# A change to a kernel

A Trainium2 kernel in raw Bass. Each change is traced through the code before it is run; then its result is given, and at the end why.

## The inputs

From the reference program:

~~~python
D_MODEL = 1024
BATCH = 1
SEQ = 256
DEPTH = 2
CHUNK = 64
Q_BLOCK = 128
EPS = 1e-6
ML_HEADS = 4
ML_HD = 256
ML_W = ML_HEADS * ML_HD
ML_CONV = 4
GLA_HEADS = 4
GLA_DK = 64
GLA_DV = 128
GLA_WK = GLA_HEADS * GLA_DK
GLA_W = GLA_HEADS * GLA_DV
GLA_RANK = 16
GLA_TAU = 16.0
DSA_HEADS = 4
DSA_HD = 128
DSA_W = DSA_HEADS * DSA_HD
IDX_HEADS = 8
IDX_DIM = 64
TOPK_MAX = 256
REL_BUCKETS = 32
REL_MAX_DIST = 128
D_MIX = ML_W + GLA_W + DSA_W
COLUMN_LAYOUT = (
    ('ml_q', ML_W), ('ml_k', ML_W), ('ml_v', ML_W), ('ml_o', ML_W), ('ml_z', ML_W),
    ('ml_i', ML_HEADS), ('ml_f', ML_HEADS),
    ('gla_q', GLA_WK), ('gla_k', GLA_WK), ('gla_v', GLA_W), ('gla_a', GLA_RANK), ('gla_r', GLA_W),
    ('dsa_q', DSA_W), ('dsa_k', DSA_W), ('dsa_v', DSA_W), ('dsa_z', DSA_W),
    ('idx_q', IDX_HEADS * IDX_DIM), ('idx_k', IDX_DIM), ('idx_w', IDX_HEADS),
)
N_IN = sum(width for _, width in COLUMN_LAYOUT)
DEPTH_2 = 1
D_FF = 2816
A_HEADS = 8
A_HEAD_DIM = 64
def setup_inputs(seed=0):
    out = dict(first_inputs(seed))
    for name, value in second_inputs(seed + 1).items():
        if name != "x":
            out[name + "_2"] = value
    return out
def setup_inputs(seed=0):
    import zlib
    import numpy as np
    out = dict(_drawn_inputs(seed))
    spreads = {}
    factors = {'ml_conv_b': 6.504,
     'ml_b_i': 64.0,
     'ml_norm_g': 4.247,
     'gla_b_a': 8.0,
     'gla_norm_g': 6.184,
     'dsa_q_g': 8.0,
     'dsa_k_g': 8.0,
     'rel_bias': 3.843,
     'ffn1_norm_2': 3.202,
     'mix_norm_2': 3.166,
     'gmlp_ln_g_2': 8.0,
     'gmlp_ln_b_2': 51.002,
     'gmlp_b_s_2': 4.285,
     'b_gate_2': 8.0,
     'ffn2_norm_2': 3.488}
    for name, (base, spread) in spreads.items():
        noise = np.random.default_rng([zlib.crc32(name.encode()), seed]).standard_normal(out[name].shape)
        drawn = base * np.exp(spread * noise) if base else spread * noise
        out[name] = jnp.asarray(drawn.astype(out[name].dtype))
    for name, factor in factors.items():
        out[name] = (out[name] * factor).astype(out[name].dtype)
    return out
~~~

## The kernel

This version passes the check below. Parts that the changes do not touch are left out, as marked.

~~~python
from contextlib import ExitStack
import numpy as np
import concourse.bass as bass
from concourse import mybir
F32 = mybir.dt.float32
F32R = mybir.dt.float32r
I32 = mybir.dt.int32
ALU = mybir.AluOpType
ACT = mybir.ActivationFunctionType
AX_X = mybir.AxisListType.X
P = 128
D = 1024
T = 256
KT = D // P
LAYERS = 2
EPS = 1e-6
RAW = 5
RING = 5
SLOT = 1024
R_IK, R_IQ, R_DQ, R_DK, R_GQ, R_GK, R_GV, R_DV = 1, 2, 6, 8, 10, 12, 14, 16
R_MQ, R_MV, R_DZ, R_GR, R_MO, R_MZ, R_END = 18, 34, 38, 42, 46, 54, 62
DQ_SLOT = 6
MQ_SLOT = 26
GATED = R_END - R_DZ
IN_SLOTS, OUT_SLOTS = 74, 16
EARLY, M_EARLY = 6, 8
# ... lines 27 to 29 left out
FFN_TILES = 2816 // P
FFN_SLOTS = 3 * FFN_TILES
MIX_IN_SLOTS, GATE_SLOTS, BRANCH_SLOTS, MIX_OUT_SLOTS = 20, 16, 8, 8
# ... lines 33 to 35 left out
MIX_OUT_AT = BRANCH_AT + BRANCH_SLOTS
FFN2_AT = MIX_OUT_AT + MIX_OUT_SLOTS
# ... lines 38 to 72 left out
C_ID, C_ONE, C_TRI = 0, P, 2 * P
# ... lines 74 to 78 left out
YS = 4
V_G, V_MG, V_GG, V_DQ, V_DK, V_GAINS = 0, 8, 16, 20, 21, 22
V_CW, V_CB, V_GB, V_BI, V_BF, V_WA = 22, 86, 102, 104, 105, 106
V_END = V_WA + 256
U_F1, U_MIX, U_F2, U_FIN, U_GAINS, U_B = 0, 8, 16, 24, 32, 32
U_END = U_B + 16
# ... lines 85 to 89 left out
N_UPDATES = 4
FINAL = LAYERS + 3
# ... lines 92 to 99 left out
def build(nc, d, out):
    ctx = ExitStack()
    with ctx:
# ... lines 103 to 107 left out
        ring = sb("ring", [P, RING, 2, SLOT], F32R)
# ... lines 109 to 112 left out
        gains2 = sb("gains2", [P, U_END])
# ... lines 114 to 117 left out
        ys = sb("ys", [P, YS, 2, T], F32R)
        var = sb("var", [P, 1024])
        rms = sb("rms", [P, 1024])
        iw = sb("iw", [P, 2, 8])
# ... lines 122 to 135 left out
        gs = sb("gs", [P, 3, 512])
# ... lines 137 to 146 left out
        wa = rden[:, :]
        tiny = sb("tiny", [P, 1])
        y = sb("y", [P, 16, T])
        xn = y[:, 0:8, :]
        rows = mq[:, 6, :]
        scaled = ex[:, 2:4, :]
        sqs = y[:, 8:16, :].rearrange("p a t -> p (a t)")
# ... lines 154 to 174 left out
        ps = [ctx.enter_context(nc.psum_tensor(f"ps{b}", [P, 512], F32)) for b in range(8)]
        var_ps, rms_ps = ps[7][:, 0:T], ps[7][:, T:2 * T]
# ... lines 177 to 183 left out
        bias_rows = nc.dram_tensor("bias_rows", [4, P, HOT], F32)
        ident = const[:, C_ID:C_ID + P]
        ones = const[:, C_ONE:C_ONE + P]
# ... lines 187 to 193 stand in the diff
        conv_out conv_e mqk_in ms mp mnum num_ev den den_sq hsq hssq hvar hrms
        sum_out x_new ffn_e ffn_h a_ps a_max a_e a_p a_T a_T_ev a_pv a_pv_ev
        at_done wT_in wT_cut ln_in ge_t ge_e ge_done ln_v ln_r vln sg sg_done mo_e merged stored""".split()
        S = {n: sem(n) for n in names}
# ... lines 198 to 200 left out
        def both(r):
            return r.rearrange("p (o t) -> p o t", o=1).broadcast_to((P, 2, T))
        block = ctx.enter_context(nc.Block())
        @block.sync
        def _(sp):
            def fetch(g, slot):
                p = g % LAYER_SLOTS
                if g < FFN1_AT and DQ_SLOT <= p < DQ_SLOT + 8:
                    first, q = slot - (p - DQ_SLOT) % 4, (p - DQ_SLOT) % 4
# ... lines 210 to 212 left out
                else:
                    sp.dma_start(raw[:, g % RAW, :], d["w"][slot]).then_inc(slot_in[g % RAW], 16)
            sp.dma_start(par[:, V_G:V_MG], d["par"][0][:, V_G:V_MG]).then_inc(S["g_in"], 16)
            fetch(0, 0)
            sp.dma_start(x[:, 4:KT, :], d["x"][:, 4:KT, :]).then_inc(x_in[1], 16)
            for g in range(1, RAW):
                fetch(g, g)
            sp.dma_start(const[:, C_LEV:], d["const"][:, C_LEV:]).then_inc(S["rest_in"], 16)
            sp.dma_start(par2[:], d["par2"]).then_inc(S["par2_in"], 16)
            def load_forget_weights(it):
                if it:
                    sp.wait_ge(S["gl_ps"], it)
                sp.dma_start(wa[64:80, :], d["par"][it][0:16, V_WA:V_END]).then_inc(S["wa_in"], 16)
            sp.wait_ge(S["pads"], 3)
# ... lines 227 to 235 left out
            def load_bias(it):
                sp.wait_ge(S["bias_out"], 16)
                sp.wait_ge(S["dvar"], it * 2 + 1)
                for u, (h0, nh, n, first) in enumerate(((0, 4, P, T - 1), (0, 2, T, P - 1), (2, 2, T, P - 1))):
                    src = bass.AP(bias_rows, h0 * P * HOT + first, [[HOT - 1, P], [P * HOT, nh], [1, n]])
                    sp.dma_start(biasm[:, u, :].rearrange("p (h n) -> p h n", h=nh), src)\
                        .then_inc(S["bias_in"], 16)
            for g in range(RAW, TOTAL_SLOTS):
                if g in (BIAS_AT, LAYER_SLOTS + BIAS_AT):
                    load_bias(g // LAYER_SLOTS)
                if g == LAYER_SLOTS:
# ... lines 247 to 259 stand in the diff
        def _(pool):
            step = Steps(pool, S["pool_steps"])
            def split(p, reg=0, per=0):
                g = p + RING
                if not on_vector(p):
                    pool.wait_ge(S["hi"], reg * per + (g + 1))
                    for a in range(0, SLOT, SLOT // 2):
                        part = slice(a, a + SLOT // 2)
                        last = pool.tensor_tensor(ring[:, g % RING, 1, part], raw[:, g % RAW, part],
                                                  ring[:, g % RING, 0, part].bitcast(F32), ALU.subtract)
# ... lines 270 to 275 left out
            pool.memset(wa[:], 0.0).then_inc(S["pads"], 1)
# ... lines 277 to 287 left out
            for it in range(LAYERS):
                def decay_mask(h):
                    pool.wait_ge(S["dec_e"], it * 4 + h + 1)
                    pool.tensor_tensor(dec[:, h, 0:P], dec[:, h, 0:P], tri, ALU.mult)
                    pool.tensor_tensor(dec[:, h, 2 * P:3 * P], dec[:, h, 2 * P:3 * P], tri,
                                       ALU.mult).then_inc(S["dec_m"], 1)
                def level_keys(lv):
# ... lines 295 to 298 left out
                    def first(ap):
# ... lines 300 to 317 left out
            def ffn(at):
                for p in range(at, at + FFN_SLOTS):
                    if p + RING < TOTAL_SLOTS:
                        split(p)
            ffn(FFN1_AT)
            pool.wait_ge(S["par2_in"], 16)
            wT = dec[:, :, :].rearrange("p a n -> p (a n)")[:, 0:1024].rearrange("p (g i) -> p g i", g=8)
            for p in range(MIX_AT, FFN2_AT):
                split(p)
                g = p - MIX_AT - 14
                if g == 0:
                    pool.wait_ge(S["wT_in"], 16)
# ... lines 330 to 338 stand in the diff
        def _(act):
            step = Steps(act, S["act_steps"])
            act.dma_start(x[:, 0:4, :], d["x"][:, 0:4, :]).then_inc(x_in[0], 16)
# ... lines 342 to 347 left out
            def inverse_root(n, v, r, ready, count, done):
                act.wait_ge(ready, count)
                step(act.activation(r, v, ACT.Ln))
                act.activation(r, r, ACT.Exp, scale=-0.5).then_inc(done, 1)
# ... lines 352 to 354 left out
            def split(p, reg=0, per=0):
                g = p + RING
                if p >= 0:
# ... lines 358 to 367 stand in the diff
                for k in ks:
                    if n is None:
                        act.wait_ge(x_in[k // 4], 16)
                    else:
                        act.wait_ge(S["x_new"], n * N_UPDATES + (k // 2 + 1))
                    act.activation(xs[:, k, 0, :], x[:, k, :], ACT.Identity, scale=g[:, col + k:col + k + 1])\
                        .then_inc(S["u_hi"], 1)
            def factor(n):
                inverse_root(n, var_ps, rms[:, 0:T], S["var0"], n + 1, S["rms0"])
            def norm(n, g, col, used):
                for k in range(KT):
                    act.wait_ge(S["x_f"], n * (KT // 2) + (k // 2 + 1))
                    if k < KT - 1:
                        act.wait_ge(S["xs_free"], n * (KT - 1) + (k + 1))
                    else:
                        act.wait_ge(S["slots_used"], used)
                    act.activation(xs[:, k, 0, :], xn_ps(k), ACT.Identity, scale=g[:, col + k:col + k + 1])\
                        .then_inc(S["x_hi"], 1)
# ... lines 386 to 395 left out
            for h in range(4):
                act.wait_ge(S["bias_ps"], h + 1)
                act.activation(relu4[:, h, :], ps[4 + h][:, 0:HOT], ACT.Copy, scale=-1.0).then_inc(S["bias_sb"], 1)
# ... lines 399 to 402 left out
            for it in range(LAYERS):
                act.wait_ge(S["par_in"], it * 16 + 16)
                def row_results():
                    act.wait_ge(S["early"], it * EARLY + 1)
# ... lines 407 to 412 left out
                def evacuate(r):
# ... lines 414 to 425 left out
                    elif r < R_MV:
# ... lines 427 to 429 left out
                        ins = act.activation(ca[:, m % 2, :], src[:, 0:T], ACT.Identity,
                                             scale=par[:, V_CW + 4 * m + 3:V_CW + 4 * m + 4],
# ... lines 432 to 437 left out
                    else:
                        m = r - R_DZ
                        if R_MO <= r < R_MZ:
                            dst = src[:, T:2 * T]
                        else:
                            dst = ex[:, m % 4, :]
                            if m >= 4:
                                act.wait_ge(S["gated"], it * GATED + m - 3)
                        ins = act.activation(dst, src[:, 0:T], ACT.Tanh, scale=0.5)
                    ins.then_inc(S["evac"], 1)
                def gate_softplus():
                    act.wait_ge(S["gatef"], it + 1)
                    step(act.activation(gate[0:4, G_E, :], gate[0:4, G_E, :], ACT.Exp, scale=-1.0))
                    act.activation(gate[0:4, G_E, :], gate[0:4, G_E, :], ACT.Ln, bias=1.0).then_inc(S["gateln"], 1)
# ... lines 452 to 454 left out
                        bank = ps[4 + 2 * (p % 2) + e]
                        act.activation(bank[:, 0:384], bank[:, 0:384], ACT.Relu).then_inc(S["idx_relu"], 1)
# ... lines 457 to 463 stand in the diff
                    act.wait_ge(S["gl_abs"], it + 1)
                    step(act.activation(gs[:, 1, :], gs[:, 1, :], ACT.Exp, scale=-1.0))
                    act.activation(gs[:, 1, :], gs[:, 1, :], ACT.Ln, bias=1.0).then_inc(S["gl_ln"], 1)
                def decay_top(h):
                    act.wait_ge(S["rows"], it * 4 + h + 1)
                    act.activation(emr[:, h, :], ps[6 + h % 2][:, T:2 * T], ACT.Exp, scale=-1.0).then_inc(S["emr_in"], 1)
                def decay(h):
                    act.wait_ge(S["dec_d"], it * 4 + h + 1)
                    act.activation(dec[:, h, :], dec[:, h, :], ACT.Exp, scale=-1.0).then_inc(S["dec_e"], 1)
                def level_exp(lv):
# ... lines 474 to 477 left out
                    dst = gs[:, 2, :].rearrange("p (m n) -> p m n", n=n)
# ... lines 479 to 482 left out
                def across():
                    act.wait_ge(S["lev_ps"], it * (LEVELS + 1) + LEVELS + 1)
                    for e in range(2):
                        act.activation(gax[:, e, :, :].rearrange("p a t -> p (a t)"), ps[6 + e][:, 0:T],
                                       ACT.Copy).then_inc(S["levx_ev"], 1)
                def dsa_square(w, tt):
                    if w:
                        act.wait_ge(S["evac"], it * R_END + R_DK + tt + 1)
# ... lines 491 to 498 left out
                def dsa_across(w, c):
                    act.wait_ge(S["tokT"], it * 4 + 2 * w + c + 1)
                    dst = dqk[:, 4 * w + 2 * c:4 * w + 2 * c + 2, :].rearrange("p a t -> p (a t)")
# ... lines 502 to 624 left out
            act.wait_ge(S["x_new"], (LAYERS + 1) * N_UPDATES)
# ... lines 626 to 628 left out
            def ffn(at, n, h_done, last):
                def gate_tanh(f):
                    act.wait_ge(S["ffn_t"], h_done + f + 1)
                    act.activation(ex[:, f % 2, :], ex[:, 2 + f % 2, :], ACT.Tanh, scale=0.5)\
                        .then_inc(S["ffn_e"], 1)
                def product_hi(f):
                    act.wait_ge(S["ffn_h"], h_done + f + 1)
                    act.activation(ys[:, f % YS, 0, :], ca[:, f % 2, :], ACT.Copy).then_inc(S["y_hi"], 1)
                def next_split(p):
                    if p + RING < TOTAL_SLOTS:
                        split(p)
                def tile(f):
                    p = at + 4 + 3 * (f - 2)
                    gate_tanh(f)
                    next_split(p)
                    product_hi(f)
                    next_split(p + 1)
                    if p + 2 < at + FFN_SLOTS - 2:
                        next_split(p + 2)
                log_and_exp()
                split(at)
                factor(n)
                act.preload_act_table(ACT.Tanh)
                split(at + 1)
                gate_tanh(0)
                gate_tanh(1)
                split(at + 2)
                product_hi(0)
                split(at + 3)
                product_hi(1)
                for f in range(2, FFN_TILES):
                    tile(f)
# ... lines 661 to 668 stand in the diff
            def m_evacuate(r):
                done = MIX_AT + (r + 1 if r < 8 else 12 if r < 10 else 16 if r < 12 else r + 5)
                act.wait_ge(S["slots_used"], done)
                src = ps[r % 4]
                if r < 10:
                    ins = act.activation(dv[:, r - 8, :], src[:, :], ACT.Copy)
                elif r < 12:
                    ins = act.activation(gv[:, r - 10, :], src[:, :], ACT.Copy)
                elif r < 16:
                    ins = act.activation(y[:, r - 12, :], src[:, 0:T], ACT.Copy)
                else:
                    c, dst = r - 16, mq if r < 24 else dqk
# ... lines 681 to 689 left out
            def turned(h):
# ... lines 691 to 693 left out
                act.activation(pml[:, h % 2, :], ps[7][:, 0:384], ACT.Copy).then_inc(S["a_T_ev"], 1)
# ... lines 695 to 698 left out
            def gelu_tanh(c):
                act.wait_ge(S["ge_t"], c + 1)
                act.activation(gs[:, c % 2, :], gs[:, c % 2, :], ACT.Tanh, scale=GELU_B).then_inc(S["ge_e"], 1)
            def branch_hi(k):
                if k < 4:
                    act.wait_ge(S["a_pv_ev"], k + 1)
                else:
                    act.wait_ge(S["sg_done"], k - 3)
                    act.wait_ge(S["xs_free"], (LAYERS + 1) * (KT - 1) + k - 3)
# ... lines 708 to 726 left out
            for r in range(M_EARLY):
                act.wait_ge(S["early"], LAYERS * EARLY + r + 1)
                act.sem_inc(S["evac"], 1)
# ... lines 730 to 738 left out
            def merged(n):
                act.wait_ge(S["merged"], n + 1)
                if n >= YS:
                    act.wait_ge(S["slots_used"], MIX_OUT_AT + n - YS + 1)
                act.activation(ys[:, n % YS, 0, :], mq[:, n, :], ACT.Copy).then_inc(S["y_hi"], 1)
# ... lines 744 to 746 left out
            for n in range(YS):
                merged(n)
            split(BRANCH_AT + KT - 1)
            for n in range(KT):
                if n < KT - 1:
                    split(MIX_OUT_AT + n)
                if n + YS < KT:
                    merged(n + YS)
            early(4, par2, U_F2)
            squares(4)
# ... lines 757 to 766 stand in the diff
            tt, ts, stt = dve.tensor_tensor, dve.tensor_scalar, dve.scalar_tensor_tensor
            def flat(ap):
                return ap.rearrange("p a t -> p (a t)")
            def refine(v, r):
                step(tt(v, v, r, ALU.mult))
                step(tt(v, v, r, ALU.mult))
                step(stt(r, v, -3.0, r, ALU.add, ALU.mult))
            def mean_square(dst, src, n, done):
                ts(dst, src, 1.0 / n, EPS, ALU.mult, ALU.add).then_inc(done, 1)
            def split(p, reg=0, per=0):
                g = p + RING
# ... lines 778 to 781 left out
            def early_lo(n, g, col, first=False, ks=range(KT)):
                for k in ks:
                    dve.wait_ge(S["u_hi"], n * KT + (k + 1))
                    if first and k % 2 == 0:
                        dve.wait_ge(x_in[k // 4], 16)
                        dve.sem_inc(S["x_new"], 1)
                    stt(xs[:, k, 1, :], x[:, k, :], g[:, col + k:col + k + 1], xs[:, k, 0, :].bitcast(F32),
                        ALU.mult, ALU.subtract).then_inc(S["u_lo"], 1)
            def add_squares(n):
                for b in range(1, 4):
                    dve.wait_ge(S["sq"], n * 4 + b + 1)
# ... lines 793 to 796 left out
                ins.then_inc(S["sq_sum"], 1)
            def factor(n, copy=False):
                dve.wait_ge(S["ssq"], n + 1)
                mean_square(var_ps, ps[4][:, 0:T], D, S["var0"])
                dve.wait_ge(S["rms0"], n + 1)
                v, r = var_ps, rms[:, 0:T]
                step(tt(v, v, r, ALU.mult))
                step(tt(v, v, r, ALU.mult))
                if copy:
                    stt(rms_ps, v, -3.0, r, ALU.add, ALU.mult)
                step(stt(r, v, -3.0, r, ALU.add, ALU.mult))
# ... lines 808 to 828 left out
            def update_x(n, slots, by):
                for b in range(4):
                    if b < 3:
                        dve.wait_ge(S["sum_out"], n * 3 + b + 1)
                    else:
                        dve.wait_ge(S["slots_used"], slots)
                    dst = flat(x[:, 2 * b:2 * b + 2, :])
                    ins = stt(dst, ps[4 + b][:, :], by, dst, ALU.mult, ALU.add)
                    ins.then_inc(S["x_new"], 1)
                dve.wait_ge(S["x_new"], n * N_UPDATES + 2 * N_UPDATES)
# ... lines 839 to 855 left out
            for it in range(LAYERS):
# ... lines 857 to 867 left out
                def gate_abs():
                    evacuated(0)
                    stt(gate[0:4, G_E, :], gate[0:4, G_F, :], -1.0, gate[0:4, G_F, :], ALU.mult, ALU.max).then_inc(S["gatef"], 1)
                def gate_scan():
                    dve.wait_ge(S["gateln"], it + 1)
                    step(stt(gate[0:4, G_LF, :], gate[0:4, G_F, :], 0.0, gate[0:4, G_E, :], ALU.min, ALU.subtract))
                    step(dve.tensor_tensor_scan(gate[0:4, G_CUM, :], gate[0:4, G_LF, :], gate[0:4, G_LF, :], 0.0,
                                                ALU.add, ALU.min))
                    tt(gate[0:4, G_A, :], gate[0:4, G_I, :], gate[0:4, G_CUM, :], ALU.subtract).then_inc(S["arow"], 1)
                    dve.wait_ge(S["arow"], it * 3 + 1)
                    dve.tensor_tensor_scan(gate[0:4, G_M, :], gate[0:4, G_A, :], gate[0:4, G_A, :], 0.0,
                                           ALU.max, ALU.max).then_inc(S["arow"], 1)
                    dve.wait_ge(S["arow"], it * 3 + 2)
                    tt(gate[0:4, G_FM, :], gate[0:4, G_CUM, :], gate[0:4, G_M, :], ALU.add).then_inc(S["arow"], 1)
                def gate_columns():
                    dve.wait_ge(S["gateT"], it + 1)
                    dve.tensor_copy(aT[:, :, :], ps[4][:, 384:392].rearrange("p (t h) -> p t h", t=2))\
                        .then_inc(S["gateT_ev"], 1)
# ... lines 886 to 892 stand in the diff
                    for e in range(2):
                        h = 2 * p + e
                        dve.wait_ge(S["idx_relu"], it * 8 + h + 1)
                        for k, (a, b) in enumerate(((0, P), (P, 3 * P))):
                            src, w = ps[4 + 2 * (p % 2) + e][:, a:b], iw[:, k, h:h + 1]
                            if h == 0:
                                ins = ts(score[:, a:b], src, w, None, ALU.mult)
                            else:
                                ins = stt(score[:, a:b], src, w, score[:, a:b], ALU.mult, ALU.add)
# ... lines 902 to 906 left out
                def forget_abs():
                    dve.wait_ge(S["gl_x"], it + 1)
                    stt(gs[:, 1, :], gs[:, 0, :], -1.0, gs[:, 0, :], ALU.mult, ALU.max).then_inc(S["gl_abs"], 1)
# ... lines 910 to 928 left out
                def decay(h):
                    dve.wait_ge(S["emr_in"], it * 4 + h + 1)
# ... lines 931 to 950 left out
                def level_distance(lv):
# ... lines 952 to 956 left out
                    here = cum_ps.rearrange("p c (m n) -> p c m n", n=n)
# ... lines 958 to 968 left out
                def level_take(lv):
# ... lines 970 to 975 left out
                    for e in range(2):
                        src = ps[6 + e][:, :].rearrange("p (a m n) -> p a m n", a=4, n=n)[:, :, :, half:]
                        dst = gat4[:, e, :, :].rearrange("p a (m n) -> p a m n", n=n)[:, :, :, half:]
# ... lines 979 to 1023 left out
                def convolve(m):
                    evacuated(R_MQ + m)
                    w = par[:, V_CW + 4 * m:V_CW + 4 * m + 4]
                    dst = ca[:, m % 2, :]
# ... lines 1028 to 1040 left out
                def conv_silu(m):
                    dve.wait_ge(S["conv_e"], it * 16 + m + 1)
                    dst = mq[:, m, :] if m < 8 else mk[:, m - 8, :]
# ... lines 1044 to 1148 left out
            def ffn(at, n, h_done, y_done, last):
# ... lines 1150 to 1153 left out
                def up(f, slot):
                    dve.wait_ge(S["slots_used"], slot + 1)
                    stt(ca[:, f % 2, :], ps[2 * (f % 2) + 1][:, 0:T], -0.5, rms[:, 0:T], ALU.mult, ALU.mult)\
                        .then_inc(S["ffn_u"], 1)
                def up_gate(f):
                    dve.wait_ge(S["ffn_u"], h_done + f + 1)
                    step(tt(ca[:, f % 2, :], ca[:, f % 2, :], ex[:, 2 + f % 2, :], ALU.mult))
                def product(f):
                    dve.wait_ge(S["ffn_e"], h_done + f + 1)
# ... lines 1163 to 1190 left out
                product(1)
                product_lo(1)
                split(at + 2)
# ... lines 1194 to 1201 stand in the diff
                        split(p)
            ffn(FFN1_AT, 2, 0, LAYERS * OUT_SLOTS, False)
            def softmax(h):
                dve.wait_ge(S["a_ps"], h + 1)
                L = lg[:, h % 2, 0:384]
                step(stt(L, ps[4 + h % 2][:, 0:384], -1.0, const[:, C_CAUS:C_CAUS + 384], ALU.mult, ALU.subtract))
# ... lines 1208 to 1217 left out
            def gelu_in(c):
                dve.wait_ge(S["evac"], LAYERS * R_END + (12 if c < 2 else 16))
# ... lines 1220 to 1251 left out
            def spatial(pr):
# ... lines 1253 to 1255 left out
                dst = ps[4 + pr][:, T:2 * T]
# ... lines 1257 to 1293 left out
            dve.wait_ge(S["evac"], LAYERS * R_END + 32)
            y_done = LAYERS * OUT_SLOTS + FFN_TILES
            def merge(n):
# ... lines 1297 to 1300 left out
                tt(mq[:, n, :], a, dqk[:, n, :], ALU.add).then_inc(S["merged"], 1)
            for n in range(KT):
                if n == KT - 1:
                    for i in range(YS):
                        split_y(mq[:, i, :], i % YS, y_done + i + 1)
                split(BRANCH_AT + n)
                merge(n)
            for n in range(KT):
                if n < KT - 1:
                    split(MIX_OUT_AT + n)
                if n + YS < KT:
                    split_y(mq[:, n + YS, :], n % YS, y_done + n + YS + 1)
            update_x(3, FFN2_AT, 0.5)
            early_lo(4, par2, U_F2)
# ... lines 1315 to 1326 stand in the diff
            def sum_squares(n):
                if n == 0:
                    pe.wait_ge(S["bias_sb"], 1)
                    pe.wait_ge(S["const_in"], 16)
                pe.wait_ge(S["sq_sum"], n + 1)
                for c in range(2):
                    last = mm(ps[4][:, 0:T], ones, sqs[:, c * T:(c + 1) * T], start=(c == 0), stop=(c == 1))
                last.then_inc(S["ssq"], 1)
            PARTS = ((0, 0), (0, 1), (1, 0))
            def tile_product(bank, half, slot, rhs, ks=range(KT), at=0, ready=None, freed=False, first=True, final=True):
# ... lines 1337 to 1339 left out
                for i, (k, wp, xp) in enumerate(order):
# ... lines 1341 to 1345 left out
                    if freed and (wp, xp) == PARTS[-1] and k < KT - 1:
                        last.then_inc(S["xs_free"], 1)
                return last
            def around_squares(bank, slot, n):
                tile_product(bank, 0, slot, xs_part, range(KT // 2), final=False)
                sum_squares(n)
                tile_product(bank, 0, slot, xs_part, range(KT // 2, KT), first=False).then_inc(S["slots_used"], 1)
# ... lines 1353 to 1369 left out
            def first_two(a, b, rhs, ready):
                def part(bank, slot, k, wp, xp, start=False, stop=False):
                    return mm(ps[bank][:, 0:T], ring[:, slot % RING, wp, k * P:(k + 1) * P], rhs(k, xp),
                              start=start, stop=stop)
# ... lines 1374 to 1397 left out
            def sum_slot(slot, at, first, last_one):
                for n in range(KT):
                    for j, (wp, xp) in enumerate(PARTS):
                        ins = mm(ps[4 + n // 2][:, n % 2 * T:(n % 2 + 1) * T],
                                 ring[:, slot % RING, wp, n * P:(n + 1) * P], ys[:, at, xp, :],
                                 start=(first and n % 2 == 0 and j == 0), stop=(last_one and j == 2),
                                 skip_group_check=True)
                    if last_one and n % 2 and n < KT - 1:
                        ins.then_inc(S["sum_out"], 1)
                ins.then_inc(S["slots_used"], 1)
            def early_ready(n):
                def ready(k, part):
                    if part == 0:
                        pe.wait_ge(S["u_hi"], n * KT + (k + 1))
                    else:
                        pe.wait_ge(S["u_lo"], n * KT + (k + 1))
                return ready
            def norm_ready(n):
                def ready(k, part):
                    if part == 0:
                        pe.wait_ge(S["x_hi"], n * KT + (k + 1))
                    else:
                        pe.wait_ge(S["x_lo"], n * KT + (k + 1))
# ... lines 1421 to 1434 left out
            for it in range(LAYERS):
# ... lines 1436 to 1439 left out
                def bank_free(r):
# ... lines 1441 to 1444 left out
                    elif r - 4 >= EARLY:
                        evacuated(r - 4)
                    elif r >= 4:
                        pe.wait_ge(S["early"], it * EARLY + r - 4 + 1)
# ... lines 1449 to 1456 stand in the diff
                    pe.wait_ge(S["arow"], it * 3 + 1)
                    pe.wait_ge(S["idx_used"], it * 4 + 1)
                    for tt in range(2):
                        last = mm(ps[4][:, 384 + 4 * tt:388 + 4 * tt], gate[0:4, G_A, tt * P:(tt + 1) * P],
                                  ident[0:4, 0:4], start=True, stop=True)
                    last.then_inc(S["gateT"], 1)
                def spread_rows(h):
                    if h == 0:
                        pe.wait_ge(S["gateT_ev"], it + 1)
# ... lines 1466 to 1468 left out
                    elif h > 1:
                        pe.wait_ge(S["emr_in"], it * 4 + h - 1)
                        pe.wait_ge(S["dec_d"], it * 4 + h - 1)
                    mm(ps[6 + h % 2][:, :], pick[:, h, :], rows_r, start=True, stop=True).then_inc(S["rows"], 1)
# ... lines 1473 to 1480 stand in the diff
                    else:
                        pe.wait_ge(S["idx_used"], it * 4 + p - 1)
                    two = ps[4 + 2 * (p % 2)], ps[5 + 2 * (p % 2)]
                    halves = [slice(64 * e, 64 * e + 64) for e in range(2)]
                    for e, rows in enumerate(halves):
                        mm(two[e][:, 0:P], iq[rows, p, 0:P], ik[rows, 0:P], start=True, stop=True)
                    for e, rows in enumerate(halves):
                        mm(two[e][:, P:3 * P], iq[rows, p, P:T], ik[rows, :],
# ... lines 1489 to 1496 stand in the diff
                        pe.wait_ge(S["k_scaled"], it + 1)
                    else:
# ... lines 1499 to 1509 left out
                def level(lv):
# ... lines 1511 to 1514 left out
                    else:
                        evacuated(R_GK + 1)
                        pe.wait_ge(S["gl_x"], it + 1)
                        pe.wait_ge(S["dec_d"], it * 4 + 4)
                        pe.wait_ge(S["emr_in"], it * 4 + 4)
                    for tt in range(2) if lv < LEVELS else (0,):
                        for pr in range(2):
# ... lines 1522 to 1527 left out
                            for e in range(2):
                                rows = slice(64 * e, 64 * e + 64)
# ... lines 1530 to 1550 left out
                def dsa_logits(u):
# ... lines 1552 to 1557 left out
                    heads, n, ts = (range(4), P, slice(0, P)) if u == 0 else \
# ... lines 1559 to 1614 left out
                def ml_squares(g):
# ... lines 1616 to 1618 left out
                    sq = mq[:, 4 * g:4 * g + 4, :].rearrange("p (h c) t -> p h c t", h=2)
# ... lines 1620 to 1637 left out
                for p in range(IN_SLOTS):
                    done = results_at(p)
                    if p in VALUE_SLOTS:
                        r, q = VALUE_SLOTS[p]
# ... lines 1642 to 1647 stand in the diff
                            pe.wait_ge(S["x_lo"], it * KT + 2 * q + 2)
                        value_slot((r % 4, (r + 1) % 4), p, q, r < R_GQ)
                    else:
# ... lines 1651 to 1654 left out
                        elif r > 1:
# ... lines 1656 to 1659 left out
                            tile_product(r % 4, 0, p, xs_part, freed=(r == EARLY - 1)).then_inc(S["slots_used"], 1)
# ... lines 1661 to 1672 left out
                for i in range(OUT_SLOTS):
                    arrived(IN_SLOTS + i)
                    pe.wait_ge(S["y_lo"], it * OUT_SLOTS + (i + 1))
# ... lines 1676 to 1682 stand in the diff
                here(at + 2)
                around_squares(2, at + 2, n)
                here(at + 3)
                tile_product(3, 0, at + 3, xs_part).then_inc(S["slots_used"], 1)
                for f in range(2, FFN_TILES):
                    slot = at + 4 + 3 * (f - 2)
                    if f == 2:
                        pe.wait_ge(S["ffn_t"], h_done + 1)
                    else:
                        pe.wait_ge(S["y_lo"], y_done + f - 1)
                    here(slot)
                    tile_product(2 * (f % 2), 0, slot, xs_part).then_inc(S["slots_used"], 1)
                    here(slot + 1)
                    if f == 2:
                        pe.wait_ge(S["ffn_u"], h_done + 1)
                    tile_product(2 * (f % 2) + 1, 0, slot + 1, xs_part).then_inc(S["slots_used"], 1)
# ... lines 1699 to 1705 stand in the diff
                    pe.wait_ge(S["y_lo"], y_done + f + 1)
                    sum_slot(slot, f % YS, False, f == FFN_TILES - 1)
            ffn(FFN1_AT, 2, 0, LAYERS * OUT_SLOTS)
            def m_evac(r):
                pe.wait_ge(S["evac"], LAYERS * R_END + r + 1)
            def scores2(h):
                rows = slice(64 * (h % 2), 64 * (h % 2) + 64)
# ... lines 1713 to 1765 left out
            for p in range(MIX_IN_SLOTS + GATE_SLOTS):
                slot = MIX_AT + p
                if 8 <= p < 16:
# ... lines 1769 to 1773 left out
                    if r == M_EARLY:
                        pe.wait_ge(S["x_hi"], LAYERS * KT + 2 * q + 2)
                        pe.wait_ge(S["x_lo"], LAYERS * KT + 2 * q + 2)
# ... lines 1777 to 1793 left out
            for n in range(KT):
# ... lines 1795 to 1800 left out
                for g in range(2):
                    last = tile_product(n % 4, g, slot, lambda k, part: branch(4 * g + k, part), range(4), at=4 * g,
                                        ready=(lambda k, part: pe.wait_ge(
                                            S["b_lo" if part else "b_hi"], 4 * g + k + 1)) if n == 0 else None)
                    if n == KT - 1 and g == 0:
                        last.then_inc(S["at_done"], 1)
                last.then_inc(S["slots_used"], 1)
            for k in range(KT):
# ... lines 1809 to 1821 stand in the diff
    large = exact + (np.log(np.maximum(n, 1).astype(np.float32) / np.float32(exact))
                     / np.float32(np.log(128 / exact)) * np.float32(half - exact)).astype(np.int32)
    return np.where(rel > 0, half, 0) + np.where(n < exact, n, np.minimum(large, half - 1))
# ... lines 1825 to 1848 left out
def layer_weights(w, wo):
# ... lines 1850 to 1852 left out
    c, at = {}, 0
# ... lines 1854 to 1856 left out
    rows = np.zeros((D, P), np.float32)
# ... lines 1858 to 1868 left out
def kernel(**a):
# ... lines 1870 to 1880 left out
    both = in_tiles(np.concatenate([a["w_branch_attn_2"][0], a["w_branch_gmlp_2"][0]], 0))
# ... lines 1882 to 1916 left out
~~~

## The check

Each version is built for the chip and then run in the instruction-level simulator with its race detector on. The run must end, and the outputs must be finite and agree with the reference within bounds. A version can fail by a data race, a semaphore race, a deadlock, NaN or inf, wrong values, a read of memory that it has not written, or a refusal by the build. The simulator fills memory that was never written with NaN and refuses most reads of bytes that still belong to an earlier tile.

## Change 1, to the kernel above

~~~diff
--- before.py
+++ after.py
@@ -187,7 +187,7 @@
         tri = const[:, C_TRI:C_TRI + P]
         names = """g_in const_in par_in par2_in rb_in bias_ps bias_sb bias_out bias_in pads hi y_hi y_lo x_f x_hi b_hi b_lo rest_in tap
         dve_steps act_steps pool_steps slots_used evac gated
-        sq ssq var0 rms0 u_hi u_lo early xs_free sq_sum rms_last last_f x_g ffn_t ffn_u x_lo gatef gateln arow gateT gateT_ev iwT iwT_ev rows dec_d dec_e dec_m emr_in
+        sq ssq var0 rms0 end_out end_x end_sq end_fold end_var end_rms end_r end_ps end_xg end_sb u_hi u_lo early xs_free sq_sum last_f ffn_t ffn_u x_lo gatef gateln arow gateT gateT_ev iwT iwT_ev rows dec_d dec_e dec_m emr_in
         gl_ps gl_x gl_abs gl_ln gl_cum lev_d lev_e lev_q lev_k lev_ps lev_ev levx_ev
         gout gout_ev gsq gssq gvar grms idx_ps idx_relu idx_used pen
         dsq dvar drms k_scaled q_fac tokT dqk_in rows_hi rows_lo bias_r pick_in wa_in dl_ps dl dl_max dl_e dl_p dT dT_ev dpv dpv_ev
@@ -247,13 +247,11 @@
                     load_forget_weights(1)
                 sp.wait_ge(lo[g % RAW], g // RAW)
                 fetch(g, stored_at(g))
-            for k in range(0, KT, 2):
-                if k < KT - 2:
+            for k in (0, 2, 6, 4):
+                if k == 6:
+                    sp.wait_ge(S["last_f"], 1)
+                else:
                     sp.wait_ge(S["x_f"], FINAL_AT + k // 2 + 1)
-                    if k == KT - 4:
-                        sp.wait_ge(S["last_f"], 1)
-                else:
-                    sp.wait_ge(S["last_f"], 2)
                 sp.dma_start(out[:, k:k + 2, :], xn[:, k:k + 2, :]).then_inc(S["stored"], 16)
             sp.wait_ge(S["stored"], 16 * (KT // 2))
         @block.gpsimd
@@ -330,9 +328,8 @@
                 if 0 <= g < 8:
                     pool.tensor_tensor(wT[:, g, :], wT[:, g, :], tri, ALU.mult).then_inc(S["wT_cut"], 1)
             ffn(FFN2_AT)
-            pool.wait_ge(S["x_g"], 3)
-            pool.wait_ge(S["rms_last"], 1)
-            pool.tensor_tensor(xn[:, KT - 3, :], xn[:, KT - 3, :], rms[:, 0:T], ALU.mult).then_inc(S["last_f"], 1)
+            pool.wait_ge(S["end_xg"], 8)
+            pool.wait_ge(S["end_sb"], 1)
             pool.tensor_tensor(xn[:, KT - 2:KT, :], xn[:, KT - 2:KT, :], both(rms[:, 0:T]), ALU.mult)\
                 .then_inc(S["last_f"], 1)
         @block.scalar
@@ -358,10 +355,10 @@
                     act.wait_ge(S["slots_used"], reg * per + (p + 1))
                 act.wait_ge(slot_in[g % RAW], reg * (16 * per // RAW) + 16 * (g // RAW + 1))
                 act.activation(ring[:, g % RING, 0, :], raw[:, g % RAW, :], ACT.Copy).then_inc(S["hi"], 1)
-            def squares(n, last=False):
+            def squares(n):
                 for b in range(4):
                     act.wait_ge(S["x_new"], n * N_UPDATES + (b + 1))
-                    act.activation(ps[3][:, :] if b == 0 and not last else sqs[:, b * 512:(b + 1) * 512],
+                    act.activation(ps[3][:, :] if b == 0 else sqs[:, b * 512:(b + 1) * 512],
                                    x[:, 2 * b:2 * b + 2, :].rearrange("p a t -> p (a t)"), ACT.Square)\
                         .then_inc(S["sq"], 1)
             def early(n, g, col, ks=range(KT)):
@@ -457,7 +454,7 @@
                 def forget_gate():
                     act.wait_ge(S["gl_ps"], it + 1)
                     for c in range(2):
-                        ins = act.activation(gs[:, 0, c * T:(c + 1) * T], ps[5][:, c * T:(c + 1) * T],
+                        ins = act.activation(gs[:, 0, c * T:(c + 1) * T], ps[1][:, c * T:(c + 1) * T],
                                              ACT.Identity, bias=par[:, V_GB + c:V_GB + c + 1])
                     ins.then_inc(S["gl_x"], 1)
                 def forget_softplus():
@@ -661,8 +658,7 @@
                 if not last:
                     act.wait_ge(S["par2_in"], 16)
                     early(n + 1, par2, U_MIX)
-                squares(n + 1, last)
-                if not last:
+                    squares(n + 1)
                     for p in range(at + FFN_SLOTS - 2, at + FFN_SLOTS):
                         split(p)
             ffn(FFN1_AT, 2, 0, False)
@@ -757,10 +753,29 @@
             split(FFN2_AT - 1)
             ffn(FFN2_AT, 4, FFN_TILES, True)
             log_and_exp()
-            for k in range(KT - 3, KT):
+            def end_square(a, b):
+                act.wait_ge(S["end_x"], a // 2 + 1 if b - a == 2 else a - 2)
+                act.activation(sqs[:, a * T:b * T], x[:, a:b, :].rearrange("p a t -> p (a t)"), ACT.Square)\
+                    .then_inc(S["end_sq"], 1)
+            def end_gain(k):
                 act.activation(xn[:, k, :], x[:, k, :], ACT.Identity, scale=gains2[:, U_FIN + k:U_FIN + k + 1])\
-                    .then_inc(S["x_g"], 1)
-            factor(FINAL)
+                    .then_inc(S["end_xg"], 1)
+            end_square(0, 2)
+            end_square(2, 4)
+            for k in range(3):
+                end_gain(k)
+            end_square(4, 6)
+            end_square(6, 7)
+            end_square(7, 8)
+            for k in range(3, 5):
+                end_gain(k)
+            act.wait_ge(S["end_var"], 1)
+            step(act.activation(rms[:, 512:514], var[:, 0:2], ACT.Ln))
+            act.activation(rms[:, 512:514], rms[:, 512:514], ACT.Exp, scale=-0.5).then_inc(S["end_rms"], 1)
+            for k in range(5, 8):
+                end_gain(k)
+            act.wait_ge(S["end_ps"], 1)
+            act.activation(rms[:, 0:T], ps[5][:, 0:T], ACT.Copy).then_inc(S["end_sb"], 1)
         @block.vector
         def _(dve):
             step = Steps(dve, S["dve_steps"])
@@ -886,7 +901,7 @@
                     dve.wait_ge(S["gateT_ev"], it + 1)
                 def index_columns():
                     dve.wait_ge(S["iwT"], it + 1)
-                    ts(iw[:, :, :], ps[4][:, 0:16].rearrange("p (t h) -> p t h", t=2), 8.0 ** -0.5, None,
+                    ts(iw[:, :, :], ps[0][:, 0:16].rearrange("p (t h) -> p t h", t=2), 8.0 ** -0.5, None,
                        ALU.mult).then_inc(S["iwT_ev"], 1)
                     dve.wait_ge(S["iwT_ev"], it + 1)
                 def index_sum(p):
@@ -1194,8 +1209,8 @@
                 split(at + 3)
                 for f in range(2, FFN_TILES):
                     tile(f)
-                update_x(n, at + FFN_SLOTS, 0.25)
                 if not last:
+                    update_x(n, at + FFN_SLOTS, 0.25)
                     early_lo(n + 1, par2, U_MIX)
                     add_squares(n + 1)
                     for p in range(at + FFN_SLOTS - 2, at + FFN_SLOTS):
@@ -1315,12 +1330,34 @@
             add_squares(4)
             split(FFN2_AT - 1)
             ffn(FFN2_AT, 4, FFN_TILES, y_done + KT, True)
-            factor(FINAL, True)
-            dve.sem_inc(S["rms_last"], 1)
-            for k in range(KT - 3):
-                ins = stt(xn[:, k, :], x[:, k, :], gains2[:, U_FIN + k:U_FIN + k + 1], rms_ps, ALU.mult, ALU.mult)
-                if k % 2 or k == KT - 4:
-                    ins.then_inc(S["x_f"], 1)
+            def end_update(a, b):
+                dve.wait_ge(S["end_out"], a // 2 + 1)
+                dst = flat(x[:, a:b, :])
+                stt(dst, ps[4 + a // 2][:, a % 2 * T:a % 2 * T + (b - a) * T], 0.25, dst, ALU.mult, ALU.add)\
+                    .then_inc(S["end_x"], 1)
+            def end_fold(a, b, n, squares_done):
+                dve.wait_ge(S["end_sq"], squares_done)
+                return tt(sqs[:, a * T:(a + n) * T], sqs[:, a * T:(a + n) * T], sqs[:, b * T:(b + n) * T], ALU.add)
+            end_update(0, 2)
+            end_update(2, 4)
+            end_fold(0, 2, 2, 2).then_inc(S["end_fold"], 1)
+            end_update(4, 6)
+            dve.wait_ge(S["end_fold"], 1)
+            end_fold(0, 1, 1, 2).then_inc(S["end_fold"], 1)
+            end_fold(4, 5, 1, 3).then_inc(S["end_fold"], 1)
+            end_update(6, 7)
+            end_update(7, 8)
+            dve.wait_ge(S["ssq"], FINAL + 1)
+            mean_square(var[:, 0:2], ps[4][:, 0:2], D, S["end_var"])
+            dve.wait_ge(S["end_rms"], 1)
+            v, r = var[:, 0:2], rms[:, 512:514]
+            step(tt(v, v, r, ALU.mult))
+            step(tt(v, v, r, ALU.mult))
+            stt(r, v, -3.0, r, ALU.add, ALU.mult).then_inc(S["end_r"], 1)
+            dve.wait_ge(S["end_ps"], 1)
+            for k in range(0, KT - 2, 2):
+                dve.wait_ge(S["end_xg"], k + 2)
+                tt(xn[:, k:k + 2, :], xn[:, k:k + 2, :], both(ps[5][:, 0:T]), ALU.mult).then_inc(S["x_f"], 1)
         @block.tensor
         def _(pe):
             mm = pe.matmul
@@ -1449,8 +1486,9 @@
                 def index_columns():
                     evacuated(0)
                     pe.wait_ge(S["rest_in"], 16)
+                    pe.wait_ge(S["early"], it * EARLY + 5)
                     for tt in range(2):
-                        last = mm(ps[4][:, 8 * tt:8 * tt + 8], rows[:, tt * P:(tt + 1) * P], ident[:, 96:104],
+                        last = mm(ps[0][:, 8 * tt:8 * tt + 8], rows[:, tt * P:(tt + 1) * P], ident[:, 96:104],
                                   start=True, stop=True)
                     last.then_inc(S["iwT"], 1)
                 def gate_columns():
@@ -1473,8 +1511,8 @@
                 def index_logits(p):
                     evacuated(R_IQ + 3)
                     if p == 0:
-                        pe.wait_ge(S["iwT_ev"], it + 1)
-                        pe.wait_ge(S["gl_x"], it + 1)
+                        pe.wait_ge(S["x_hi"], it * KT + 4)
+                        pe.wait_ge(S["x_lo"], it * KT + 4)
                     elif p == 1:
                         pe.wait_ge(S["x_hi"], (it + 1) * KT)
                         pe.wait_ge(S["x_lo"], (it + 1) * KT)
@@ -1489,8 +1527,9 @@
                            start=True, stop=True).then_inc(S["idx_ps"], 1)
                 def forget_gate():
                     pe.wait_ge(S["wa_in"], 16 * it + 16)
+                    pe.wait_ge(S["early"], it * EARLY + 6)
                     for c in range(2):
-                        last = mm(ps[5][:, c * T:(c + 1) * T], wa[:, c * P:(c + 1) * P], rows, start=True, stop=True)
+                        last = mm(ps[1][:, c * T:(c + 1) * T], wa[:, c * P:(c + 1) * P], rows, start=True, stop=True)
                     last.then_inc(S["gl_ps"], 1)
                 def dsa_across(w, c):
                     if w:
@@ -1642,6 +1681,9 @@
                         if q == 0:
                             bank_free(r)
                             bank_free(r + 1)
+                        if q == 0 and r == R_DK:
+                            pe.wait_ge(S["iwT_ev"], it + 1)
+                            pe.wait_ge(S["gl_x"], it + 1)
                         arrived(p)
                         if r == EARLY:
                             pe.wait_ge(S["x_hi"], it * KT + 2 * q + 2)
@@ -1676,7 +1718,30 @@
                     sum_slot(IN_SLOTS + i, i % YS, i == 0, i == OUT_SLOTS - 1)
             def here(n):
                 pe.wait_ge(lo[n % RAW], n // RAW + 1)
-            def ffn(at, n, h_done, y_done):
+            def end_sums(slot, y_done):
+                first = FFN_TILES - 3
+                def part(n, tiles):
+                    for i in tiles:
+                        for j, (wp, xp) in enumerate(PARTS):
+                            ins = mm(ps[4 + n // 2][:, n % 2 * T:(n % 2 + 1) * T],
+                                     ring[:, (slot + i) % RING, wp, n * P:(n + 1) * P], ys[:, (first + i) % YS, xp, :],
+                                     start=False, stop=(i == 2 and j == 2), skip_group_check=True)
+                    return ins
+                here(slot + 1)
+                pe.wait_ge(S["y_lo"], y_done + first + 2)
+                for n in range(4):
+                    part(n, (0, 1))
+                here(slot + 2)
+                pe.wait_ge(S["y_lo"], y_done + first + 3)
+                for n in range(4):
+                    ins = part(n, (2,))
+                    if n % 2:
+                        ins.then_inc(S["end_out"], 1)
+                part(4, (0, 1, 2))
+                part(5, (0, 1, 2)).then_inc(S["end_out"], 1)
+                part(6, (0, 1, 2))
+                part(7, (0, 1, 2)).then_inc(S["end_out"], 1)
+            def ffn(at, n, h_done, y_done, last=False):
                 here(at)
                 here(at + 1)
                 first_two((0, at), (1, at + 1), xs_part, early_ready(n))
@@ -1699,7 +1764,11 @@
                     here(slot + 2)
                     if f == 2:
                         pe.wait_ge(S["y_lo"], y_done + 1)
-                    sum_slot(slot + 2, (f - 2) % YS, f == 2, False)
+                    if not last or f < FFN_TILES - 1:
+                        sum_slot(slot + 2, (f - 2) % YS, f == 2, False)
+                if last:
+                    end_sums(at + FFN_SLOTS - 3, y_done)
+                    return
                 for f in range(FFN_TILES - 2, FFN_TILES):
                     slot = at + FFN_SLOTS - FFN_TILES + f
                     here(slot)
@@ -1809,13 +1878,24 @@
                 here(MIX_OUT_AT + k)
                 pe.wait_ge(S["y_lo"], LAYERS * OUT_SLOTS + FFN_TILES + k + 1)
                 sum_slot(MIX_OUT_AT + k, k % YS, k == 0, k == KT - 1)
-            ffn(FFN2_AT, 4, FFN_TILES, LAYERS * OUT_SLOTS + FFN_TILES + KT)
-            for b in range(N_UPDATES):
-                pe.wait_ge(S["sq"], FINAL * N_UPDATES + b + 1)
-                for a in range(2):
-                    last = mm(ps[4][:, 0:T], ones, sqs[:, (2 * b + a) * T:(2 * b + a + 1) * T],
-                              start=(b == 0 and a == 0), stop=(b == N_UPDATES - 1 and a == 1))
-            last.then_inc(S["ssq"], 1)
+            ffn(FFN2_AT, 4, FFN_TILES, LAYERS * OUT_SLOTS + FFN_TILES + KT, True)
+            def end_squares(k, first=False, final=False):
+                for c in range(2):
+                    last = mm(ps[4][:, c:c + 1], sqs[:, k * T + c * P:k * T + (c + 1) * P], ones[:, 0:1],
+                              start=(first and c == 0), stop=(final and c == 1), skip_group_check=True)
+                return last
+            pe.wait_ge(S["end_fold"], 3)
+            end_squares(0, first=True)
+            end_squares(4)
+            pe.wait_ge(S["end_sq"], 4)
+            end_squares(6)
+            pe.wait_ge(S["end_sq"], 5)
+            end_squares(7, final=True).then_inc(S["ssq"], 1)
+            pe.wait_ge(S["end_r"], 1)
+            for c in range(2):
+                last = mm(ps[5][:, c * P:(c + 1) * P], rms[:, 512 + c:513 + c].broadcast_to((P, P)), ident,
+                          start=True, stop=True)
+            last.then_inc(S["end_ps"], 1)
 def bucket(rel):
     half, exact = 16, 8
     n = np.abs(rel)
~~~

### Trace

1. Hunks in order.
- Names: ten `end_*` semaphores added; `rms_last`, `x_g` removed.
- SP: stores ordered 0, 2, 6, 4; k=6 waits `last_f` 1.
- Pool: waits `end_xg` 8, `end_sb` 1; scales `xn[:, 6:8]` only.
- ACT `squares` loses `last`; `forget_gate` reads `ps[1]`; `squares(n + 1)` only when not last.
- ACT tail: `end_square`, `end_gain`, Ln/Exp into `rms[:, 512:514]`, copy `ps[5]` to `rms[:, 0:T]`.
- DVE `index_columns` reads `ps[0]`; `update_x` skipped when last; new tail.
- PE: `index_columns` to `ps[0]` after `early` 5; `index_logits(0)` waits `x_hi`/`x_lo` 4 in place of `iwT_ev`/`gl_x`; `forget_gate` to `ps[1]` after `early` 6; waits for `iwT_ev`, `gl_x` at `r == R_DK`; `end_sums`; `end_squares`; broadcast matmul into `ps[5]`.

2. Banks 0 and 1. Result r uses bank `r % 4`. With `EARLY = 6`, results 4 and 5 hold banks 0 and 1; `bank_free` shows result j is released at `early` = `it * EARLY + j + 1`, so 5 and 6 release exactly results 4 and 5. The next writers are r = 8 = `R_DK` and r+1 = 9. Do they overwrite before DVE and ACT read? The new waits `iwT_ev`, `gl_x` at `q == 0 and r == R_DK` close it, as those are incremented on the reading instructions. `VALUE_SLOTS` and the call positions of the two helpers are left out; `r < R_GQ` in `value_slot` fits r = 6, 8.

3. `index_logits(0)` writes `ps[4]`, `ps[5]`. The last earlier readers are the norm through `xn_ps(k)`, whose definition is left out; p = 1 (banks 6, 7) waits for all 8 tiles, and p = 0 now waits for tiles 0..3. `evacuated(R_IQ + 3)` remains. The dropped waits guarded data that now sits in banks 0 and 1.

4. `end_sums`. FFN_TILES = 22, FFN_SLOTS = 66. At f = 21, slot = at+4+57 = at+61, so the skipped `sum_slot` is slot at+63 with tile 19. `end_sums(at + 63)` has first = 19: i = 0, 1, 2 pair slots at+63, 64, 65 with tiles 19, 20, 21 in `ys` slots 3, 0, 1. The old tail gave f = 20 slot at+66-22+20 = at+64, which agrees. `here(slot + 2)` at f = 21 is still executed; `y_lo` waits are y_done+21 and y_done+22, matching the old `y_done + f + 1`. All matmuls have `start=False` and add to groups opened at f = 2. Each n gets all three tiles once.

5. `slots_used` now stops at at+63 (63 increments: slots at..at+62). Does anything wait higher? `split(p)` runs only for p+5 < TOTAL_SLOTS = at+66, so p ≤ at+60, wait at+61. `up(21)` waits on slot at+62, value at+63, reachable. `update_x` with at+66 is skipped. Every printed wait is met. `ys` slot 1 for tile 21 was last read by tile 17's sum at f = 19, before slot at+61 completes.

6. `end_out` counts: 1 after n = 1, 2 after n = 3, 3 after n = 5, 4 after n = 7. `end_update(0,2)` waits 1, reads bank 4; PE then writes only banks 5, 6, 7. (2,4) waits 2, (4,6) 3, (6,7) and (7,8) wait 4, reading bank 7 columns 0:256 and 256:512. No bank is read while PE writes it.

7. `end_x`: 1..5 in that order. `end_square` waits: (0,2) 1, (2,4) 2, (4,6) 3, (6,7) 6-2 = 4, (7,8) 5. `end_gain(0..2)` follow the wait for 2, gains 3..7 follow the wait for 5. `xn` = `y[:, 0:8]` and `sqs` = `y[:, 8:16]` are disjoint; their earlier readers precede `ssq` 5 and `merged`, on which this tail depends through PE and DVE.

8. Folds. (0,2,2) waits `end_sq` 2; (0,1,1) follows `dve.wait_ge(S["end_fold"], 1)`, closing the same-engine read-after-write; (4,5,1) waits `end_sq` 3. PE waits `end_fold` 3, then uses blocks 0, 4, then 6 after `end_sq` 4, 7 after 5. Block 0 holds tiles 0..3, block 4 tiles 4, 5: all eight are counted. Cycle check: ACT's square(4,6) needs `end_x` 3, issued on DVE before fold 3; no loop.

9. `end_squares` into `ps[4][:, 0:2]`. DVE's read of bank 4 is `end_update(0,2)`, whose `end_x` 1 precedes `end_sq` 1 and hence `end_fold`. Only the first matmul has `start`; column 1 finds its bit clear and overwrites, then both columns accumulate. The Trainium skill's page "PSUM — Partial Sum Buffer" gives this as the working idiom for two groups on disjoint columns of one bank. Operands are fp32, out [128 tokens, 1].

10. `ssq`: FINAL = 5; five `sum_squares` calls plus this one give 6 = `FINAL + 1`. `mean_square` writes `var[:, 0:2]`; `end_var` orders ACT's Ln; `step` orders Exp; `end_rms` orders the refinement, with `step` between dependent ops. r becomes (v r² − 3) r, the same form as `factor`, applied against `gains2` as before. Earlier users of `var` and `rms[:, 512:514]` are left out, and lie in phases before FFN2.

11. Broadcast matmul: out[m, n] = Σ_k r[k, c]·ident[k, n] = r[n, c], the factor of token c·128+n in every partition. Bank 5's read by `end_update(2,4)` precedes `end_r` through `end_x`, `end_sq`, `ssq`. Two `start=True` writes on disjoint columns clear only bits. Whether a stationary operand with step 0 is accepted, the Trainium skill does not say.

12. Readers of `ps[5][:, 0:T]` after `end_ps` 1. ACT: `act.wait_ge(S["end_ps"], 1)` then `act.activation(rms[:, 0:T], ps[5][:, 0:T], ACT.Copy)`. DVE: `dve.wait_ge(S["end_ps"], 1)`, then for k = 0 `end_xg` 2, long met, then `tt(..., both(ps[5][:, 0:T]), ALU.mult)`. Does anything order the two? `end_xg` 2, 4, 6 come from gains issued before ACT's copy, so they say nothing of it; `end_sb` is waited on only by Pool; ACT waits on nothing from DVE after `end_var`. One increment releases both engines onto bank 5, all four quadrants, at once. The PSUM page states that a ScalarE read with a VectorE read of one bank and quadrant raises the collision error and returns wrong data, reads against reads included. The removed code kept DVE on `rms_ps` in bank 7 and Pool on SBUF `rms`, with no ACT read.

13. Rest. Pool waits `end_sb` and `end_xg` 8 before touching `xn[:, 6:8]`. DVE gives three `x_f` increments for k = 0, 2, 4, as the old code did (k = 1, 3, 4), and SP waits FINAL_AT + 1, 2, 3. `last_f` reaches 1. ACT's write of `rms[:, 0:T]` follows `up(21)` through `y_lo`.

14. Weighing. Counts, indices and accumulation hold, and no printed wait is unreachable. The one open fault is step 12: two unordered PSUM readers in bank 5, present on every schedule. The zero-step stationary operand of step 11 is an unproven build risk. The forecast is a PSUM bank conflict at the end of the kernel, with a pass as the alternative if read against read goes unflagged.

Verdict before the run: it fails with a data race (chance of passing: 36 in 100).

### Result

The version failed with a data race.

~~~text
PsumBankConflict: PSUM bank conflict (core 0): DVE READ(ps5) and the earlier Activation READ(ps5) both use PSUM bank 5, partitions 0-31, and nothing orders them: the earlier instruction is Activation instruction #1020 and engine DVE is only synchronized with Activation instructions through #1016.
Prior Instruction I-4441 : ACT Activation wait:S[end_ps]>=1 out=[dt.float32@rms_set:[[1024, 128], [1, 256]]] in=[dt.float32@ps5_set:[[512, 128], [1, 256]], 0, 1, 0] func=ActivationFunctionType.Copy  update:S[end_sb]++1
Current Instruction I-6880 : DVE TensorTensor wait:S[end_xg]>=2 out=[dt.float32@y_set:[[4096, 128], [1, 512]]] in=[dt.float32@y_set:[[4096, 128], [1, 512]], dt.float32@ps5_set:[[512, 128], [0, 2], [1, 256]]] op=AluOpType.mult  update:S[x_f]++1
~~~

## Trying a fix

Step 12 found this: Activation #1020 (I-4441) copies `ps[5]`, while DVE's I-6880 knows Activation only through #1016, likely the `end_rms` Exp. DVE must wait for the copy's own increment, `end_sb`, which already follows `end_ps`.

~~~diff
--- before.py
+++ after.py
@@ -1355,5 +1355,5 @@
             step(tt(v, v, r, ALU.mult))
             stt(r, v, -3.0, r, ALU.add, ALU.mult).then_inc(S["end_r"], 1)
-            dve.wait_ge(S["end_ps"], 1)
+            dve.wait_ge(S["end_sb"], 1)
             for k in range(0, KT - 2, 2):
                 dve.wait_ge(S["end_xg"], k + 2)
~~~

`end_sb` rises when the ACT copy completes, so all three DVE reads of bank 5 come after it, and the PE write is ordered through ACT. ACT waits on nothing from DVE after `end_var`, printed before this wait, so no cycle arises. Pool still waits for the same count of 1. The remaining risk is a second fault in left-out users of `var`, `rms` or banks 0 and 1; the matmul with step 0 already passed the build. Chance of passing: 88 in 100.

The patched version passed the check.

The pass confirms that waiting for `end_sb` orders the two reads; the patched version was not run on a chip. It cures the fault and gives up the overlap of the copy with VectorE's first product. "DVE must wait" is too strong: the ScalarE copy could wait for the last `x_f` instead. The forecast's "ACT waits on nothing from DVE" holds for direct waits only: `end_ps` follows DVE's `end_r`, raised before the patched wait.

## Why change 1 failed

The rule comes from the Trainium skill's page "PSUM — Partial Sum Buffer": two engines may not use one bank and quadrant at once, reads against reads included. By that page a chip is harmed too: it raises a collision error and the readers mostly get wrong data. Before the change VectorE alone read the factor in PSUM, as `rms_ps`, and Pool read its copy in SBUF, so no second reader needed ordering.

The trace in hindsight. Step 12 decided it and holds, its clause that ACT waits on nothing from DVE after `end_var` as far as direct waits go. The counts of steps 4 to 8 recount correctly.

The results settle two doubts: the checker flags read against read, and the build accepts the zero-step stationary operand of step 11, which the patched version keeps. Steps 2, 3, 7, 10 and 13 rested in part on left-out lines (`VALUE_SLOTS`, `xn_ps`, earlier readers of `y`, earlier users of `var`, the value of `FINAL_AT`). The trace named no second fault, and the patched version showed none.

To carry over. When a change gives a PSUM result a second reader on another engine, check that the two reads are ordered by a semaphore or lie in different banks or quadrants. A shared wait on the producer's increment releases both together and orders neither against the other.
